# A change to a kernel

A Trainium2 kernel in raw Bass. Each change is traced through the code before it is run; then its result is given, and at the end why.

## The inputs

From the reference program:

~~~python
D_MODEL = 1024
BATCH = 1
SEQ = 1024
DEPTH = 1
DEC_BATCH = 8
DEC_SEQ = 8
PAST_LEN = 256
PAGE_SIZE = 128
HEAD_DIM = 64
N_HEADS = D_MODEL // HEAD_DIM
H_A = (3 * N_HEADS) // 8
G_B = N_HEADS // 4
H_C = N_HEADS - H_A - G_B
W_A = H_A * HEAD_DIM
W_B = G_B * HEAD_DIM
W_C = H_C * HEAD_DIM
MIX_WIDTH = W_A + W_B + W_C
GDN_CONV = 4
GDN_CHUNK = 64
CHUNK = 128
FOX_QBLOCK = 128
D_FF = 2816
FFN_CONV = 3
N_IN = 4 * W_A + 2 * H_A + 2 * W_B + 3 * W_C + H_C
EPS = 1e-6
NEG_INF = -1e30
kernel_name = 'hymba_gdn_gmlp_fox_convffn_step'
~~~

The reference program's inputs, by name, type and shape:

~~~text
x_prompt: float32 [1, 1024, 1024]
x_sample: float32 [8, 8, 1024]
state_gdn_conv: float32 [1, 8, 3, 1152]
state_gdn_S: float32 [1, 8, 6, 64, 64]
cache_fox_k: float32 [1, 20, 128, 6, 64]
cache_fox_v: float32 [1, 20, 128, 6, 64]
cache_fox_logf: float32 [1, 20, 128, 6]
state_ffn_conv: float32 [1, 8, 2, 5632]
page_table: int32 [8, 2]
c_prompt: float32 [1, 1024]
c_sample: float32 [8, 1024]
w_ada: float32 [1, 1024, 6144]
b_ada: float32 [1, 6144]
g_pre_mix: float32 [1, 1024]
g_post_mix: float32 [1, 1024]
g_pre_ffn: float32 [1, 1024]
g_post_ffn: float32 [1, 1024]
w_in: float32 [1, 1024, 3218]
w_out: float32 [1, 1024, 1024]
gdn_conv_w: float32 [1, 4, 1152]
gdn_A_log: float32 [1, 6]
gdn_dt_bias: float32 [1, 6]
gdn_norm_g: float32 [1, 64]
chunk_ln_g: float32 [1, 256]
chunk_ln_b: float32 [1, 256]
chunk_w_s: float32 [1, 4, 128, 128]
chunk_b_s: float32 [1, 4, 128]
fox_f_bias: float32 [1, 6]
w_up: float32 [1, 1024, 5632]
ffn_conv_w: float32 [1, 3, 5632]
w_down: float32 [1, 2816, 1024]
~~~

## The kernel

This version passes the check below. Parts that the changes do not touch are left out, as marked.

~~~python
import math
from contextlib import ExitStack
import concourse.bass as bass
import numpy as np
from concourse import mybir
F32 = mybir.dt.float32
BF16 = mybir.dt.bfloat16
F32R = mybir.dt.float32r
I32 = mybir.dt.int32
ACT = mybir.ActivationFunctionType
ALU = mybir.AluOpType
AX = mybir.AxisListType
P = 128
D = 1024
KD = D // P
SEQ = 1024
NT = SEQ // P
NBATCH = 8
SSEQ = 8
NSAMP = NBATCH * SSEQ
TOK = SEQ + NSAMP
HD = 64
H_A, G_B, H_C = 6, 4, 6
W_A, W_B, W_C = H_A * HD, G_B * HD, H_C * HD
PAIRS = H_A // 2
PAGE = 128
# ... lines 27 to 35 left out
NSEQ = 1 + NBATCH
# ... lines 37 to 46 left out
NEG = -1e30
# ... lines 48 to 54 left out
C_BLK = C_CAUS + SSEQ
C_HALF = C_BLK + NBATCH
# ... lines 57 to 69 stand in the diff
    i, j = np.arange(P)[:, None], np.arange(P)[None, :]
    c[:, C_ID:C_ID + P] = i == j
# ... lines 72 to 78 left out
    for h in range(H_C):
        for q in range(SSEQ):
            r = h * SSEQ + q
            c[r, C_CAUS:C_CAUS + SSEQ] = NEG
# ... lines 83 to 88 left out
    for h in range(H_A):
        for n, terms in enumerate(COMBINED):
# ... lines 91 to 94 left out
COMBINED = (((R_BETA, 1.0),),
            ((R_GC, -1.0), (R_LNK, -0.5)),
# ... lines 97 to 122 stand in the diff
    r[:H_A, 0:SEQ:P] = 0
    r[:, SEQ::SSEQ] = 0
# ... lines 125 to 127 left out
    def __init__(self, eng, sem, base=0):
        self.eng, self.sem, self.base, self.n = eng, sem, base, 0
    def link(self, ins, K=None):
# ... lines 131 to 139 left out
    for sem, n in waits:
# ... lines 141 to 150 left out
    def sem(name, ahead=0):
        taken.append(nc.alloc_semaphore(name=name))
        if ahead:
            nc.sync.sem_inc(taken[-1], ahead)
        return taken[-1]
    return sem
def flat(ap):
    return ap.rearrange("p a n -> p (a n)")
# ... lines 159 to 178 left out
def token_projection(nc, ctx, K):
    with ExitStack() as own:
        sem = stage_semaphores(nc, own)
        sb = lambda n, s, d=F32: own.enter_context(nc.sbuf_tensor(n, s, d))
# ... lines 183 to 185 left out
        FIRST = 4
# ... lines 187 to 228 left out
        whi_set, wlo_d, wlo_p, sumsq, ms_set, r_set, xn_set, x_turned, h_set, h_chain, hi_set, lo_set, z_mm, z_out = (
            sem("tp_" + n) for n in ("whi_set wlo_d wlo_p sumsq ms_set r_set xn_set x_turned h_set h_chain hi_set lo_set "
                                     "z_mm z_out").split())
        ln_chain, ln_var, ln_v, ln_r, vln_set, mix_mm, ob_chain, ob_set, gate_set, half_set, ws_set, cv_out = (
            sem("tp_" + n) for n in "ln_chain ln_var ln_v ln_r vln_set mix_mm ob_chain ob_set gate_set half_set ws_set cv_out".split())
# ... lines 234 to 239 left out
        def _(sp):
# ... lines 241 to 274 left out
            for dst, src in ((gn[:], K.gn_d.broadcast_to([P, HD])), (lng[:], K.lng_d.broadcast_to([P, W_B])),
                             (lnb[:], K.lnb_d.broadcast_to([P, W_B])), (wsT[:], K.wsT_d), (wsT8[:], K.wsT8_d),
                             (bs[:], K.bs_d)):
                sp.dma_start(dst, src).then_inc(small_in, 16)
# ... lines 279 to 283 left out
            for k in range(STEPS):
# ... lines 285 to 303 left out
                if k == STEPS - 4:
                    sp.wait_ge(wlo_d, 4)
                    sp.wait_ge(wlo_p, 7)
                    sp.dma_start(flat(raw[:, 0]), K.w_fm_d[0].rearrange("p k n -> p (k n)")).then_inc(K.w_fm_in, 16)
# ... lines 308 to 324 left out
        def _(pool):
# ... lines 326 to 328 left out
            def norm(t):
# ... lines 330 to 333 left out
                pool.tensor_tensor(ss[0:n, t % 2, 2:3], ss[0:n, t % 2, 1:2], mhalf[0:n], ALU.pow).then_inc(r_set, 1)
# ... lines 335 to 343 left out
            def spread(t):
                n = ROWS[t]
                pool.wait_ge(ln_var, t + 1)
                pool.tensor_scalar(mv[0:n, 2:3], mv[0:n, 1:2], EPS, None, ALU.add).then_inc(ln_v, 1)
                pool.wait_ge(ln_v, t + 1)
                pool.tensor_tensor(mv[0:n, 3:4], mv[0:n, 2:3], mhalf[0:n], ALU.pow).then_inc(ln_r, 1)
            def split(r):
                s, i = r // 4, r % 4
                n = TM_PARTS[s][1]
                pool.wait_ge(whi_set, r + 1)
                pool.tensor_tensor(weights(s)[:, 1, 2 * i:2 * i + 2], raw[:, r % 2, :, 0:n], weights(s)[:, 0, 2 * i:2 * i + 2],
                                   ALU.subtract).then_inc(wlo_p, 1)
# ... lines 356 to 372 left out
        def _(pe):
# ... lines 374 to 390 left out
            def combine(g):
                pe.wait_ge(part_set, g + 1)
                after(pe, comb_out, g)
                pick = K.cst[:, C_SEL9:C_SEL9 + NSEQ]
# ... lines 395 to 416 left out
            def mix(t):
# ... lines 418 to 426 left out
                last.then_inc(mix_mm, 1)
# ... lines 428 to 449 left out
        def _(act):
# ... lines 451 to 453 left out
            def norm(t):
# ... lines 455 to 457 left out
                act.wait_ge(r_set, t + 1)
# ... lines 459 to 463 left out
            def split(r):
                s, i = r // 4, r % 4
                n = TM_PARTS[s][1]
                act.wait_ge(raw_in[r % 2], 16 * (r // 2 + 1))
                if s == 2:
                    act.wait_ge(z_mm, NTT)
                act.activation(weights(s)[:, 0, 2 * i:2 * i + 2], raw[:, r % 2, :, 0:n], ACT.Copy).then_inc(whi_set, 1)
# ... lines 471 to 509 left out
        def _(dve):
# ... lines 511 to 522 left out
            def split(r):
                s, i = r // 4, r % 4
                n = TM_PARTS[s][1]
                dve.wait_ge(whi_set, r + 1)
                dve.tensor_tensor(weights(s)[:, 1, 2 * i:2 * i + 2], raw[:, r % 2, :, 0:n], weights(s)[:, 0, 2 * i:2 * i + 2],
                                  ALU.subtract).then_inc(wlo_d, 1)
# ... lines 529 to 563 left out
            def gated(t):
# ... lines 565 to 568 left out
                dve.wait_ge(mix_mm, t + 1)
# ... lines 570 to 602 left out
def feature_projection(nc, ctx, K):
    with ExitStack() as own:
        sem = stage_semaphores(nc, own)
        sb = lambda n, s, d=F32: own.enter_context(nc.sbuf_tensor(n, s, d))
# ... lines 607 to 635 left out
        sq_set, n_mm, r_set = sem("fp_sq_set"), sem("fp_n_mm"), sem("fp_r_set")
# ... lines 637 to 641 left out
        PIECES = ((0, 512), (512, 512), (SEQ, NSAMP))
# ... lines 643 to 645 left out
        def _(sp):
            sp.dma_start(wf[:, 1], K.w_fm_d[1]).then_inc(w_in[1], 16)
            for dst, src in ((prev[:], K.gprev_d), (cw[:], K.gconv_d), (bias[:], K.bias_d), (reset[32:32 + H_A], K.reset_d[0:H_A]),
                             (reset[64:64 + H_A], K.reset_d[H_A:])):
                sp.dma_start(dst, src).then_inc(small_in, 16)
            sp.dma_start(K.vx[:, 0:NT], K.scr_v[0:SEQ].rearrange("(t p) n -> p t n", p=P)).then_inc(v_in, 16)
            sp.dma_start(K.vx[0:NSAMP, NT], K.scr_v[SEQ:TOK]).then_inc(v_in, 16)
            for i in range(FT):
# ... lines 654 to 663 left out
                if 0 <= a < FT_A:
# ... lines 665 to 668 left out
                    if a < NQK and a % PAIRS == PAIRS - 1:
                        sp.wait_ge(r_set, a + 1)
# ... lines 671 to 687 left out
        def _(pe):
            def norm(g, p):
# ... lines 690 to 693 left out
                else:
                    pe.wait_ge(r_set, 3 * g + 1)
# ... lines 696 to 704 left out
            for i in range(FT):
# ... lines 706 to 710 left out
                for kk in range(KD):
# ... lines 712 to 718 left out
                    if 0 <= t <= NT and kk == 1:
                        if t == 0:
                            pe.wait_ge(row_dve, 10)
                            pe.wait_ge(row_in, 32)
                            pe.wait_ge(r_set, NQK)
# ... lines 724 to 749 left out
            def split(i):
                pool.wait_ge(w_hi_set, i + 1)
                after(pool, fm_mm, i - 1)
                pool.tensor_tensor(w_lo[:, i % 2], K.w_fm_raw if i == 0 else wf[:, i % 2], w_hi[:, i % 2], ALU.subtract)\
                    .then_inc(w_lo_set, 1)
# ... lines 755 to 769 left out
            def split(i):
                if i == 0:
                    act.wait_ge(K.w_fm_in, 16)
                else:
                    act.wait_ge(w_in[i % 2], 16 * (i // 2 + i % 2))
                after(act, fm_mm, i - 1)
                act.activation(w_hi[:, i % 2], K.w_fm_raw if i == 0 else wf[:, i % 2], ACT.Copy).then_inc(w_hi_set, 1)
# ... lines 777 to 838 left out
        def _(dve):
# ... lines 840 to 862 left out
            def norm(g):
                after(dve, r_out, 16 * PAIRS * g)
                for p, (c, w) in enumerate(PIECES):
                    dve.wait_ge(n_mm, 3 * g + p + 1)
                    dve.tensor_scalar(rb[:, c:c + w], N_BANK[p][0:32 * PAIRS, 0:w], EPS, 1.0 if g else float(HD), ALU.add, ALU.mult)\
                        .then_inc(r_set, 1)
# ... lines 869 to 897 left out
def forgetting_attention(nc, ctx, K):
    with ExitStack() as own:
        sem = stage_semaphores(nc, own)
        sb = lambda n, s, d=F32: own.enter_context(nc.sbuf_tensor(n, s, d))
        UNITS = PAIRS * NT
        QC = 2 * P
        SPANS = (0, 3, 1, 2)
        nb = sb("fa_nb", [P, 2, 2, SEQ])
# ... lines 906 to 911 left out
        psT = [own.enter_context(nc.psum_tensor(f"fa_psT{i}", [P, 4, P], F32)) for i in range(2)]
        psO = [own.enter_context(nc.psum_tensor(f"fa_psO{i}", [P, 512], F32)) for i in range(2)]
# ... lines 914 to 933 left out
        FIRST = 2
# ... lines 935 to 944 left out
        group_of = {g[:3]: n for n, g in enumerate(groups)}
# ... lines 946 to 954 left out
        def spread(eng, n):
            u, hh, b, size = groups[n]
            q, i = u // 2, tile_of(u)
            eng.wait_ge(t_mm, n + 1)
            if q >= 2:
                eng.wait_ge(pv_mm, 2 * (q - 2) + hh + 1)
            dst, src = pt[:, hh, q % 2, b:b + size, (i % 2) * P:(i % 2 + 1) * P], psT[n % 2][:, 0:size, :]
            if on_dve[n]:
                eng.tensor_copy(dst, src).then_inc(pt_dve, 1)
            else:
                eng.activation(dst, src, ACT.Copy).then_inc(pt_act, 1)
        def output(eng, q, hh):
            j, m = q // (NT // 2), SPANS[q % (NT // 2)]
            at = rows_of[hh], 5 + j, slice(m * QC, (m + 1) * QC)
            src = psO[hh][rows_of[hh], 0:QC]
            if eng is nc.scalar:
                eng.wait_ge(pv_mm, 2 * q + hh + 1)
                eng.activation(K.h_hi[at], src, ACT.Copy).then_inc(o_act, 1)
            else:
                eng.wait_ge(o_act, 2 * q + hh + 1)
                eng.tensor_tensor(K.h_lo[at], src, K.h_hi[at], ALU.subtract).then_inc(o_dve, 1)
# ... lines 976 to 978 left out
        def _(sp):
# ... lines 980 to 985 left out
            def pages(b):
                k, t = b % 2, SEQ + b * SSEQ
                after(sp, ca_v, b - 1)
                for pg in range(NPAGE):
# ... lines 990 to 993 left out
                    src = K.clf[bass.ds(v, 1)].rearrange("a p n -> (a p) n").unsqueeze(1).broadcast_to([H_C, SSEQ, PAGE])
                    sp.dma_start(dn[:, k, rows], src).then_inc(page_in[k], 16)
# ... lines 996 to 1016 left out
        def _(pe):
# ... lines 1018 to 1087 left out
            for u in range(UNITS + 2):
# ... lines 1089 to 1094 left out
                b, step = divmod(u - FIRST, 3)
# ... lines 1096 to 1098 left out
        def _(act):
# ... lines 1100 to 1114 left out
            for u in range(UNITS + 2):
# ... lines 1116 to 1127 left out
                b, step = divmod(u - FIRST, 3)
# ... lines 1129 to 1135 left out
        def _(dve):
            dve.tensor_copy(c16[:], K.cst[:, C_ID:C_ID + 2 * P]).then_inc(c16_set, 1)
            chain = Chain(dve, at_chain)
            def maximum(u, hh):
# ... lines 1140 to 1146 left out
                if u >= 2:
                    dve.wait_ge(t_mm, group_of[u - 2, hh, i_last(u - 2)] + 1)
# ... lines 1149 to 1153 left out
            def scale(u, hh):
                dve.wait_ge(p_set, 2 * u + hh + 1)
                chain.link(dve.reciprocal(st[:, u % 2, hh, 3:4], st[:, u % 2, hh, 2:3]))
                dve.tensor_scalar(dg[:, u % 2, hh, :], K.ident, st[:, u % 2, hh, 3:4], None, ALU.mult).then_inc(dg_set, 1)
# ... lines 1158 to 1167 left out
            def scale_c(b):
                dve.wait_ge(ca_p, b + 1)
                chain.link(dve.reciprocal(stc[:, 3:4], stc[:, 2:3]))
                dve.tensor_scalar(dgc[:], K.ident[0:R, 0:R], stc[:, 3:4], None, ALU.mult).then_inc(ca_dg, 1)
# ... lines 1172 to 1176 left out
            for u in range(UNITS + 2):
                b, step = divmod(u - FIRST, 3)
# ... lines 1179 to 1202 left out
def delta_rule(nc, ctx, K):
    with ExitStack() as own:
        sem = stage_semaphores(nc, own)
        sb = lambda n, s, d=F32: own.enter_context(nc.sbuf_tensor(n, s, d))
        H, G3, NP, NG = H_A, 3, NT + 1, (NT + 2) // 2
        SEQ_OF = [NT] + list(range(NT))
        SIZE = [NSAMP] + [P] * NT
        START = [t * P for t in SEQ_OF]
        GROUP = [[0]] + [[2 * g - 1, 2 * g] for g in range(1, NG)]
# ... lines 1212 to 1221 stand in the diff
        la = sb("dr_la", [P, 3, 2, H, P])
        ko = sb("dr_ko", [P, NP, H, HD])
        bv = sb("dr_bv", [P, NP, H, HD])
        bm = sb("dr_bm", [96, 2, 16, 16])
        bt = sb("dr_bt", [96, NG, 16, 16])
        btT = sb("dr_btT", [96, 2, 16, 16])
        bx = sb("dr_bx", [96, 256])
        td = sb("dr_td", [P, NP, 2, H, 16])
        T = sb("dr_T", [P, 2, H, P])
        TT = sb("dr_TT", [P, 2, H, P])
        X = sb("dr_X", [P, H, P])
# ... lines 1233 to 1238 left out
        ss = sb("dr_ss", [P, 3, H])
        mhalf = sb("dr_mhalf", [P, H])
# ... lines 1241 to 1248 stand in the diff
        A, B = bank[0:2], bank[2:4]
# ... lines 1250 to 1259 stand in the diff
                                     "o_mm s2_set s_set osb_set sq_set red_set rn_chain rn_set oo_set og_set ot_mm h_set hh_set").split())
        sk_mm, sk_set, pick_set, st_mm, s0_scaled, s0_set, s_out = (
            sem("dr_" + n) for n in "sk_mm sk_set pick_set st_mm s0_scaled s0_set s_out".split())
# ... lines 1263 to 1271 stand in the diff
        def exp_count(i, b):
            return 6 * i + (2, 4, 5, 6)[b]
        def substitute(eng, g, first=0, last=15):
            nb = H * blocks(GROUP[g][0]) * len(GROUP[g])
            k = g % 2
            chain = Chain(eng, sub_chain, 30 * g + 2 * first)
            if first == 0:
                eng.wait_ge(m_in[k], sum(16 * len(GROUP[x]) for x in range(k, g + 1, 2)))
                eng.wait_ge(bt_init, 1 + NG)
            m, w = bm[0:nb, k], bt[0:nb, g]
            for r in range(first, last):
                left, done = 15 - r, r + 1
                x = bx[0:nb, 0:left * done].rearrange("p (t c) -> p t c", t=left)
                rest = w[:, r + 1:16, 0:done]
                chain.link(eng.tensor_tensor(x, m[:, r, r + 1:16].unsqueeze(2).broadcast_to([nb, left, done]),
                                             w[:, r, 0:done].unsqueeze(1).broadcast_to([nb, left, done]), ALU.mult))
                chain.link(eng.tensor_tensor(rest, rest, x, ALU.subtract))
            if last < 15:
                return
# ... lines 1291 to 1299 stand in the diff
                sp.dma_start(stg[:, i % 3, :, 0:n], K.scr_qkv[SEQ_OF[i], :, :, 0:n]).then_inc(g_in[i % 3], 16)
            def store(i):
                n = SIZE[i]
                sp.wait_ge(la_set, 4 * (i + 1))
                for a in range(2):
                    sp.dma_start(K.la_at(i, n, a), la[0:n, i % 3, a, :, 0:n]).then_inc(la_out[i % 3], 16)
            def gather(g):
                after(sp, sub_set, g - 1)
                row = 0
                for i in GROUP[g]:
                    sp.wait_ge(la_out[i % 3], 32 * (i // 3 + 1))
                    nb = H * blocks(i)
                    sp.dma_start(bm[row:row + nb, g % 2], K.la_blocks(i, SIZE[i])).then_inc(m_in[g % 2], 16)
                    row += nb
            def solved(g):
                sp.wait_ge(sub_set, g + 1)
                nb = blocks(GROUP[g][0])
                rows, o = H * nb * len(GROUP[g]), 8 * H * GROUP[g][0]
# ... lines 1318 to 1330 stand in the diff
                    sp.wait_ge(g_mm, 4 * (i + 7))
                    sp.wait_ge(la_out[i % 3], 96)
# ... lines 1333 to 1337 left out
                for a in (1, 0):
                    sp.dma_start(la[0:n, i % 3, a, :, 0:n], K.la_at(i, n, a)).then_inc(la_in[i % 3], 16)
            def gates(i):
                n, c0 = SIZE[i], START[i]
                if i >= 2:
# ... lines 1343 to 1350 stand in the diff
                if i + 3 < NP:
                    load(i + 3)
                if i % 2 == 1:
# ... lines 1354 to 1364 stand in the diff
            for i in range(3, NP):
                again(i)
# ... lines 1367 to 1373 stand in the diff
            sp.wait_ge(s_set, NP)
            sp.dma_start(K.p_S, S[:]).then_inc(s_out, 16)
            sp.wait_ge(s_out, 32)
        @block.gpsimd
        def _(pool):
            pool.memset(parts[:], 0.0).then_inc(p_zero, 1)
            pool.memset(mhalf[:], -0.5).then_inc(init, 1)
            pool.memset(S[:], 0.0).then_inc(s_set, 1)
            pool.memset(bt[:], 0.0).then_inc(bt_init, 1)
            pool.wait_ge(bt_init, 1)
# ... lines 1384 to 1400 stand in the diff
                    after(pool, x_mm, 6 * (i - 2))
                    expand(i, 0).then_inc(ex_set, 1)
                elif step == 1:
                    if i >= 2:
                        pool.wait_ge(vn_mm, i - 1)
                        after(pool, y_mm, 10 * (i - 2))
                    expand(i, 1).then_inc(ex_set, 1)
                else:
                    after(pool, x_mm, 6 * (i - 2) + 2 * (step - 1))
                    masked(i, step - 2)
            def norm(i):
                n = SIZE[i]
# ... lines 1413 to 1416 left out
            def gate(i):
                n = SIZE[i]
# ... lines 1419 to 1430 stand in the diff
                gl = K.gl[:, j, 8:16].unsqueeze(2).broadcast_to([P, NBATCH, HD])
                pool.tensor_tensor(S0[:, j], S0[:, j], gl, ALU.mult).then_inc(s0_scaled, 1)
            for i in range(NP):
                if i:
                    pool.wait_ge(s_set, i)
                    pool.tensor_tensor(S2[:], S[:], K.gl[:, :, i - 1:i].broadcast_to([P, PAIRS, HD]), ALU.mult).then_inc(s2_set, 1)
                    gate(i - 1)
# ... lines 1438 to 1444 stand in the diff
                    substitute(pool, 3)
            gate(NP - 1)
        @block.tensor
        def _(pe):
            def turn_kv(i):
                n = SIZE[i]
                pe.wait_ge(g_in[i % 3], 16 * (i // 3 + 1))
                for w, ps in ((1, bank_k), (2, bank_v)):
                    after(pe, kv_out, 2 * (i - 1) + w)
                    for j in range(PAIRS):
                        last = pe.transpose(ps[0:n, j * P:(j + 1) * P], stg[:, i % 3, w * PAIRS + j, 0:n], K.ident)
                    last.then_inc(kv_mm, 1)
            def mix(p):
                c, w = PIECES[p]
                pe.matmul(mixed_in[p][0:2 * H, 0:w], dc[:, D_MIX:D_MIX + 2 * H], K.rows[:, c:c + w], start=True, stop=True).then_inc(mix_mm, 1)
# ... lines 1460 to 1466 stand in the diff
                    pe.wait_ge(p_hi, (1, 2, 2, 2, 2, 3)[i])
                mask = mk16 if n == P else mk8
                for b, (e, x, nh) in enumerate(BANK):
                    after(pe, la_set, 4 * (i - 1) + b + 1)
                    ps = Q[e, x]
                    pe.matmul(ps[0:n, 0:2 * nh * n], id16[0:n, 0:n], mask[:, 0:2 * nh, :], start=True, stop=False)
                    for y in range(nh):
                        h = 4 * x + 2 * y + e
                        for a in range(2):
                            c = (2 * y + a) * n
                            last = pe.matmul(ps[0:n, c:c + n], sel16[:, 2 * h + a, 0:n], parts[:, c0:c0 + n], start=False,
                                             stop=(y == nh - 1 and a == 1))
                    last.then_inc(e_mm, 1)
            def grams(i):
                n = SIZE[i]
                seen = set()
                for x, y in ((0, 0), (0, 1), (1, 0)):
                    for e in range(2):
                        h, r = 4 * x + 2 * y + e, half[e]
                        b = 2 * x + e
                        if b not in seen:
                            pe.wait_ge(e_set, exp_count(i, b))
# ... lines 1489 to 1491 left out
                        if (x, y) != (0, 0):
                            ins.then_inc(g_mm, 1)
# ... lines 1494 to 1500 stand in the diff
                if i + 1 < NP:
                    turn_kv(i + 1)
                grams(i)
# ... lines 1504 to 1510 stand in the diff
                        pe.wait_ge(la_set, 4 * NP)
                else:
                    pe.wait_ge(ex_set, 4 * p + 4)
                    pe.wait_ge(t_set, 4 * p + 2 * (l - 1) + g + 1)
                for x in range(G3):
                    h = 2 * x + g
                    if l < 2:
                        last = pe.matmul(A[g][:, x * P:(x + 1) * P], ot[:, l, h, :], T[:, i % 2, h, :], start=True, stop=True)
# ... lines 1519 to 1522 left out
            def y_of(i, l, g):
                p = i - 1
                pe.wait_ge(x_set, 6 * p + 2 * l + g + 1)
# ... lines 1526 to 1531 stand in the diff
                        h = 2 * x + g
                        last = pe.matmul(A[g][:, x * P:(x + 1) * P], TT[:, i % 2, h, :], X[:, h, :], start=True, stop=True)
                    last.then_inc(y_mm, 1)
                for x in range(G3):
                    h = 2 * x + g
                    if l < 2:
                        last = pe.matmul(B[g][:, x * P:(x + 1) * P], X[:, h, :], TT[:, i % 2, h, :], start=True, stop=True)
                    else:
                        last = pe.matmul(B[g][0:HD, x * HD:(x + 1) * HD], X[HD:P, h, 0:HD], TT[HD:P, i % 2, h, HD:P],
                                         start=True, stop=True)
                last.then_inc(y_mm, 1)
            def state_products(i):
                n = SIZE[i]
                pe.wait_ge(g_in[i % 3], 16 * ((NP + i) // 3 + 1))
# ... lines 1546 to 1556 left out
            def new_values(i):
                n = SIZE[i]
                ps = C[2] if i else C[3]
                pe.wait_ge(r_set, i + 1)
# ... lines 1561 to 1570 left out
            def outputs(i):
# ... lines 1572 to 1582 left out
                pe.wait_ge(la_in[i % 3], 32 * (i // 3 + 1))
# ... lines 1584 to 1596 left out
            def sample_states():
                pe.wait_ge(s0_in, 16)
                pe.wait_ge(kv_out, 2 * NP)
# ... lines 1600 to 1660 left out
            turn_out(NP - 1)
        @block.scalar
        def _(act):
            def high(p):
                c, w = PIECES[p]
                act.wait_ge(mix_mm, p + 1)
# ... lines 1667 to 1689 stand in the diff
                        h = 4 * x + 2 * y + e
# ... lines 1691 to 1696 stand in the diff
                if l < 2:
                    ins = act.activation(X[:, g::2, :], A[g][:, 0:G3 * P].rearrange("p (h c) -> p h c", h=G3), ACT.Copy)
                else:
                    ins = act.activation(X[HD:P, g::2, 0:HD], A[g][HD:P, 0:G3 * HD].rearrange("p (h c) -> p h c", h=G3), ACT.Copy)
# ... lines 1701 to 1706 left out
            def values(i):
                n = SIZE[i]
# ... lines 1709 to 1712 left out
                act.activation(flat(vn[0:n]), (C[2] if i else C[3])[0:n, 0:W_A], ACT.Copy).then_inc(vn_set, 1)
# ... lines 1714 to 1753 left out
            mixed(NP - 1)
        @block.vector
        def _(dve):
# ... lines 1757 to 1763 stand in the diff
                                  by_head(K.ec[0:n, t, 2 * H:3 * H], n), ALU.mult).then_inc(kv_out, 1)
# ... lines 1765 to 1770 stand in the diff
                    d = la[0:n, i % 3, :, hs, 0:n].rearrange("p a h t -> p h a t")
                    dve.tensor_tensor(d, Q[e, x][0:n, 0:2 * nh * n].rearrange("p (h a t) -> p h a t", h=nh, a=2), d, ALU.mult)\
                        .then_inc(la_set, 1)
            def split(p):
                c, w = PIECES[p]
                after(dve, p_lo, p)
                dve.wait_ge(p_hi, p + 1)
                dve.tensor_tensor(less[:, 0:w], mixed_in[p][0:2 * H, 0:w], parts[0:2 * H, c:c + w], ALU.subtract).then_inc(p_less, 1)
                dve.wait_ge(p_less, p + 1)
                after(dve, p_out, p)
# ... lines 1781 to 1790 stand in the diff
                a, b = (x[g][:, 0:G3 * P].rearrange("p (h c) -> p h c", h=G3) for x in (A, B))
                dve.tensor_tensor(T[:, i % 2, g::2], T[:, i % 2, g::2], a, ALU.subtract).then_inc(t_set, 1)
                dve.wait_ge(y_mm, 10 * p + 4 * l + 2 * g + 2)
                dve.tensor_tensor(TT[:, i % 2, g::2], TT[:, i % 2, g::2], b, ALU.subtract).then_inc(tt_set, 1)
            def residual(i):
                n, t = SIZE[i], SEQ_OF[i]
# ... lines 1797 to 1806 left out
                dve.tensor_tensor(R[0:n], bv[0:n, i], R[0:n], ALU.subtract).then_inc(r_set, 1)
# ... lines 1808 to 1819 left out
            def out(i):
# ... lines 1821 to 1825 left out
                dve.tensor_tensor(flat(osb[0:n]), flat(oq[0:n]), (C[2] if i else C[3])[0:n, 0:W_A], ALU.add).then_inc(osb_set, 1)
# ... lines 1827 to 1836 left out
            def sums(i):
# ... lines 1838 to 1840 left out
                dve.tensor_reduce(ss[0:n, 0], sq[0:n], AX.X, ALU.add).then_inc(red_set, 1)
# ... lines 1842 to 1876 left out
def output_projection(nc, ctx, K):
    with ExitStack() as own:
        sem = stage_semaphores(nc, own)
        sb = lambda n, s, d=F32: own.enter_context(nc.sbuf_tensor(n, s, d))
# ... lines 1881 to 1897 left out
        HK = KD // 2
# ... lines 1899 to 1927 left out
        def _(pool):
            pool.memset(mhalf[:], -0.5).then_inc(half_set, 1)
            pool.wait_ge(half_set, 1)
            def step(t, i):
# ... lines 1932 to 1935 left out
                pool.tensor_tensor(ss[0:n, k, c + 2:c + 3], ss[0:n, k, c + 1:c + 2], mhalf[0:n], ALU.pow)\
                    .then_inc((r_set, r1_set)[i], 1)
# ... lines 1938 to 2044 left out
        def _(dve):
# ... lines 2046 to 2052 left out
            def residual(t):
                n, k = ROWS[t], t % 2
                dve.wait_ge(r_set, t + 1)
# ... lines 2056 to 2082 left out
    for shape in ((9, HALF), (2, TAPS_F - 1 + SEQ), (2, NBATCH, TAPS_F - 1 + SSEQ), (2 * KF, TAPS_F),
                  (2 * KF, NBATCH, TAPS_F - 1), (2 * KF, TAPS_F - 1)):
# ... lines 2085 to 2095 left out
def ffn_up(nc, ctx, K):
    with ExitStack() as own:
        sem = stage_semaphores(nc, own)
        sb = lambda n, s, d=F32: own.enter_context(nc.sbuf_tensor(n, s, d))
        HK = KD // 2
# ... lines 2101 to 2103 left out
        EVEN = ((0, HALF // 2), (HALF // 2, HALF // 2))
        BACK = ((0, PIECE), (PIECE, HALF - PIECE))
# ... lines 2106 to 2110 left out
        SPLIT = {A11: EVEN, S2: EVEN, S1: EVEN, S3: BACK, A12: EVEN, S4: BACK, A22: EVEN}
# ... lines 2112 to 2140 left out
        blocks = a11, a12, a21, a22 = tuple(raw[:, m, HK * k:HK * k + HK] for m in range(2) for k in range(2))
# ... lines 2142 to 2168 left out
        def _(sp):
            def load(j, m, k):
                sp.dma_start(raw[:, m, HK * k:HK * k + HK], K.w_up_d[2 * j + m, :, HK * k:HK * k + HK])\
                    .then_inc(K.w_up_in[2 * m + k], 16)
# ... lines 2173 to 2217 left out
        def _(pe):
# ... lines 2219 to 2239 left out
            def product(q, o, part):
                pe.wait_ge(lo_set, split_at(q + PLAIN, o))
                lane_free(q, o)
                for kk in range(HK):
                    if q == 0 and o in (S1, S2, S3, A22):
                        pe.wait_ge(td, 12 * kk + {S1: 9, S3: 10, S2: 11, A22: 12}[o])
# ... lines 2246 to 2273 left out
        def _(pool):
            for k in range(2):
                pool.memset(zp[:, k, 0:TAPS_F - 1], 0.0).then_inc(zero_set, 1)
            def lo_plain(j, n):
                pool.wait_ge(hi_set, plain_at(j, n))
                pool.tensor_tensor(weights(1, SLOT[j][n]), blocks[n], weights(0, SLOT[j][n]), ALU.subtract).then_inc(lo_set, 1)
            def early_low():
                for n, (o, x) in enumerate(NEXT):
                    pool.wait_ge(K.early_hi, n + 1)
                    pool.tensor_tensor(flat(weights(1, o)), x, flat(weights(0, o)), ALU.subtract).then_inc(K.early_lo, 1)
# ... lines 2284 to 2363 left out
        def _(act):
            act.wait_ge(zero_set, 2)
            def hi_plain(j, n):
# ... lines 2367 to 2369 left out
                act.activation(weights(0, SLOT[j][n]), blocks[n], ACT.Copy).then_inc(hi_set, 1)
# ... lines 2371 to 2381 left out
            def high(c):
                for n, (t, slot, made) in enumerate(((T1, 1, 3), (T3, 0, 5), (T2, 2, 6), (T4, 3, 8))):
                    act.wait_ge(td, 12 * c + made)
                    act.activation(t_hi[:, t, c], tmp[:, slot], ACT.Copy).then_inc(th_set, 1)
            def evict_p1(q):
                act.wait_ge(mm, PROD * q + A11 + 1)
                if q == 0:
                    act.wait_ge(td, 12 * HK)
# ... lines 2390 to 2408 left out
            def first_tap(j, k):
                if j < PLAIN:
# ... lines 2411 to 2413 left out
                    elif k == 0:
                        act.wait_ge(td, 12 * HK)
# ... lines 2416 to 2476 left out
            for o, x in NEXT:
                act.wait_ge(mm, PROD * LASTQ + o + 1)
                act.activation(flat(weights(0, o)), x, ACT.Copy).then_inc(K.early_hi, 1)
        @block.vector
        def _(dve):
            def factors(c):
# ... lines 2483 to 2486 left out
                dve.tensor_tensor(f12, K.h_hi[:, c, HALF:TOK], K.h_lo[:, c, HALF:TOK], ALU.add).then_inc(td, 1)
# ... lines 2488 to 2520 left out
            def ready(q, o):
                dve.wait_ge(mm, PROD * q + o + 1)
# ... lines 2523 to 2586 left out
def ffn_down(nc, ctx, K):
    with ExitStack() as own:
        sem = stage_semaphores(nc, own)
        sb = lambda n, s, d=F32: own.enter_context(nc.sbuf_tensor(n, s, d))
# ... lines 2591 to 2611 left out
        stack = sb("fd_stack", [P, NSAMP])
        S = sb("fd_S", [P, HF, N])
# ... lines 2614 to 2646 left out
        def step(g):
# ... lines 2648 to 2715 left out
        def _(sp):
# ... lines 2717 to 2724 left out
            def load(g):
                p, f, k = step(g)
                if g >= RING:
                    consumed(g - RING)
                for (ring, slot), quad, i, j in loads(g):
                    sp.dma_start(ring[:, k, slot], quad(i, j, f)).then_inc(raw_in[k], 16)
# ... lines 2731 to 3053 left out
def build(nc, A, O):
    K = Kernel()
    with ExitStack() as ctx:
        sb = lambda stack, n, s, d=F32, side="left": stack.enter_context(nc.sbuf_tensor(n, s, d, side=side))
        sem = lambda n: ctx.enter_context(nc.semaphore(n))
        K.x, K.cT, K.w_ada, K.b_ada, K.b_adaT, K.cst_d, K.gpre_d = A["x"], A["cT"], A["w_ada"], A["b_ada"], A["b_adaT"], A["cst"], A["gpre"]
        K.dcst_d = A["dcst"]
        K.w_tm_d, K.gn_d, K.lng_d, K.lnb_d, K.wsT_d, K.wsT8_d, K.bs_d = (A[n] for n in "w_tm gn lng lnb wsT wsT8 bs".split())
        K.w_fm_d, K.gprev_d, K.gconv_d, K.bias_d, K.reset_d = (A[n] for n in "w_fm gprev gconv bias reset".split())
        K.page_table, K.ckT, K.cv, K.clf, K.s0_d = (A[n] for n in "page_table ckT cv clf s0".split())
        K.w_out_d, K.gpost_d, K.w_up_d, K.fprev_d, K.fconv_d, K.w_down_d = (
            A[n] for n in "w_out gpost w_up fprev fconv w_down".split())
        K.y, K.v_out, K.chunk_v, K.p_gconv, K.s_gconv, K.k_out, K.logf_out, K.p_S, K.s_S, K.p_fconv, K.s_fconv = (
            O[n] for n in "y v chunk_v p_gconv s_gconv k logf p_S s_S p_fconv s_fconv".split())
        K.scr = nc.dram_tensor("scr_mod", (NSEQ, 6 * D), F32).ap()
        K.scr_x = nc.dram_tensor("scr_x1", (TOK, D), F32).ap()
        K.scr_tok = nc.dram_tensor("scr_tok", (TOK, W_A + W_B), F32).ap()
        K.scr_qkv = nc.dram_tensor("scr_qkv", (NT + 1, P, FT_A, P), F32).ap()
        scr_la = nc.dram_tensor("scr_la", (NT + 1, H_A * (P * P + P)), F32).ap()
        scr_lq = nc.dram_tensor("scr_lq", (NT + 1, P, H_A * P), F32).ap()
        K.la_at = lambda i, n, a: (head_squares(scr_la[i], n) if a else
                                   scr_lq[i, 0:n, 0:H_A * n].rearrange("s (h t) -> s h t", t=n))
        K.la_blocks = lambda i, n: diagonal_blocks(scr_la[i], n)
        K.scr_T = nc.dram_tensor("scr_T", (2, NT + 1, 8 * H_A, 256), F32).ap()
        K.scr_v = nc.dram_tensor("scr_v", (TOK, W_C), F32).ap()
        K.scr_nd = nc.dram_tensor("scr_nd", (H_C, SEQ), F32).ap()
        K.scr_y = nc.dram_tensor("scr_y", (KF, P, TOK), F32).ap()
        K.cst_in = sem("cst_in")
        K.y_kept = [sem(f"y_kept{k}") for k in range(2)]
# ... lines 3083 to 3123 left out
def diagonal_blocks(ap, n):
    step = 16 * n + 16
# ... lines 3126 to 3132 left out
def kernel(**inputs):
# ... lines 3134 to 3152 left out
    before = lambda s: np.ascontiguousarray(s.reshape(*s.shape[:2], -1, P).transpose(3, 2, 0, 1))
    arrays = {
# ... lines 3155 to 3164 left out
        "wsT8": np.tile(ws[:, :SSEQ, :SSEQ].transpose(2, 0, 1), (NBATCH, 1, NBATCH)),
# ... lines 3166 to 3183 left out
    for name, shape in OUTS.items():
# ... lines 3185 to 3205 left out
~~~

## The check

Each version is built for the chip and then run in the instruction-level simulator with its race detector on. The run must end, and the outputs must be finite and agree with the reference within bounds. A version can fail by a data race, a semaphore race, a deadlock, NaN or inf, wrong values, a read of memory that it has not written, or a refusal by the build. The simulator fills memory that was never written with NaN and refuses most reads of bytes that still belong to an earlier tile.

## Change 1, to the kernel above

~~~diff
--- before.py
+++ after.py
@@ -57,13 +57,15 @@
 C_COMB = C_HALF + 32
 C_SEL9 = C_COMB + 5 * H_A
 C_END = C_SEL9 + NSEQ
-D_SEL = 0
-D_LVL = D_SEL + 2 * H_A * P
-D_BD = D_LVL + 2 * P
-D_MASK = D_BD + P
+D_ID = 0
+D_MASK = D_ID + P // 2
 D_MASK8 = D_MASK + 2 * P
 D_MIX = D_MASK8 + 2 * NSAMP
-D_END = D_MIX + 2 * H_A
+D_LVL = D_MIX + 2 * H_A
+D_BD = D_LVL + 2 * P
+D_SEL = D_BD + P
+D_END = D_SEL + H_A * P
+D_ROOM = D_SEL
 def constants():
     c = np.zeros((P, C_END), np.float32)
     c[:, C_MASK:C_MASK + P] = np.where(np.arange(P)[None, :] <= np.arange(P)[:, None], 0.0, NEG)
@@ -97,26 +99,32 @@
             ((R_GC, 1.0), (R_LNB, 1.0), (R_LNK, -0.5)),
             ((R_GC, 1.0), (R_LNQ, -0.5)),
             ((R_REST, 1.0), (R_LNK, -0.5)))
+def pairs_of_halves(v):
+    u = np.ascontiguousarray(v, np.float32).reshape(v.shape[0], -1).view(np.uint32)
+    u = (u + 0x7fff + ((u >> 16) & 1)) >> 16
+    return np.ascontiguousarray(u.astype(np.uint16)).view(np.float32)
 def delta_constants():
     c = np.zeros((P, D_END), np.float32)
     i, j = np.arange(P)[:, None], np.arange(P)[None, :]
+    select = np.zeros((P, 2 * H_A, P), np.float32)
     for h in range(H_A):
         for a, terms in enumerate((COMBINED[3], COMBINED[2])):
             for q in range(3):
-                o = D_SEL + (2 * h + a) * P
-                c[32 * q + 2 * h + a, o:o + P] = 1
+                select[32 * q + 2 * h + a, 2 * h + a] = 1
             for r, w in terms:
                 c[r + h, D_MIX + 2 * h + a] = w
+    c[:, D_SEL:D_END] = pairs_of_halves(select)
     for n in range(2):
         s = 16 << n
         c[:, D_LVL + n * P:D_LVL + (n + 1) * P] = ((j // s) % 2 == 1) & (i // s == j // s - 1)
     c[:, D_BD:D_BD + P] = i // 16 == j // 16
-    c[:, D_MASK:D_MASK + P] = np.where(j >= i, 0.0, NEG)
-    c[:, D_MASK + P:D_MASK + 2 * P] = np.where(j > i, 0.0, NEG)
+    c[:, D_ID:D_MASK] = pairs_of_halves(i == j)
+    masks = [np.where(j >= i, 0.0, NEG), np.where(j > i, 0.0, NEG)]
+    c[:, D_MASK:D_MASK8] = pairs_of_halves(np.stack(masks + masks, 1))
     i, j = i[:NSAMP], j[:, :NSAMP]
     same = i // SSEQ == j // SSEQ
-    c[:NSAMP, D_MASK8:D_MASK8 + NSAMP] = np.where((j >= i) & same, 0.0, NEG)
-    c[:NSAMP, D_MASK8 + NSAMP:D_MASK8 + 2 * NSAMP] = np.where((j > i) & same, 0.0, NEG)
+    masks = [np.where((j >= i) & same, 0.0, NEG), np.where((j > i) & same, 0.0, NEG)]
+    c[:NSAMP, D_MASK8:D_MIX] = pairs_of_halves(np.stack(masks + masks, 1))
     return c
 def reset_rows():
     r = np.ones((2 * H_A, TOK), np.float32)
@@ -1212,10 +1220,10 @@
         BANK = ((0, 0, 2), (1, 0, 2), (0, 1, 1), (1, 1, 1))
         SPLIT = 64 + 2 * H
         PIECES = ((SEQ, NSAMP), (0, 512), (512, 512))
-        dc = sb("dr_cst", [P, D_END])
-        id16 = sb("dr_id16", [P, P], BF16)
-        mk16 = sb("dr_mk16", [P, 4, P], BF16)
-        mk8 = sb("dr_mk8", [NSAMP, 4, NSAMP], BF16)
+        dc = sb("dr_cst", [P, D_ROOM + 2 * NBATCH * HD + PAIRS * 2 * NSAMP])
+        id16 = dc[:, D_ID:D_MASK].bitcast(BF16)
+        mk16 = dc[:, D_MASK:D_MASK8].bitcast(BF16).rearrange("p (x t) -> p x t", x=4)
+        mk8 = dc[0:NSAMP, D_MASK8:D_MIX].bitcast(BF16).rearrange("p (x t) -> p x t", x=4)
         parts = sb("dr_parts", [SPLIT, TOK], BF16)
         mid = sb("dr_mid", [2 * H, 512], BF16)
         stg = sb("dr_stg", [P, 3, FT_A, P])
@@ -1241,8 +1249,8 @@
         S = sb("dr_S", [P, PAIRS, HD])
         S2 = K.w_raw[:].rearrange("p a b n -> p (a b n)")[:, PAIRS * NBATCH * HD:PAIRS * (NBATCH + 1) * HD].rearrange("p (j d) -> p j d", j=PAIRS)
         S0 = K.w_raw[:].rearrange("p a b n -> p (a b n)")[:, 0:PAIRS * NBATCH * HD].rearrange("p (j b d) -> p j b d", j=PAIRS, b=NBATCH)
-        pick = dc[0:NSAMP, D_SEL:D_SEL + 2 * NBATCH * HD].rearrange("p (w b d) -> p w b d", w=2, b=NBATCH)
-        kqT = dc[:, D_SEL + 2 * NBATCH * HD:D_SEL + 2 * NBATCH * HD + PAIRS * 2 * NSAMP].rearrange("p (j w t) -> p j w t", j=PAIRS, w=2)
+        pick = dc[0:NSAMP, D_ROOM:D_ROOM + 2 * NBATCH * HD].rearrange("p (w b d) -> p w b d", w=2, b=NBATCH)
+        kqT = dc[:, D_ROOM + 2 * NBATCH * HD:D_ROOM + 2 * NBATCH * HD + PAIRS * 2 * NSAMP].rearrange("p (j w t) -> p j w t", j=PAIRS, w=2)
         bank = [own.enter_context(nc.psum_tensor(f"dr_ps{i}", [P, 512], F32)) for i in range(8)]
         Q = {(0, 0): bank[0], (1, 0): bank[1], (0, 1): bank[2], (1, 1): bank[3]}
         bank_k, bank_v = bank[4], bank[5]
@@ -1250,10 +1258,10 @@
         mixed_in = (bank[0], bank[6], bank[7])
         sel16 = flat(X[0:SPLIT]).bitcast(BF16).rearrange("p (x t) -> p x t", x=2 * H)
         less = flat(T[0:2 * H, 1])
-        mix_mm, sel_set, p_hi, p_less, p_mid, p_lo, p_out, p_zero = (sem("dr_" + n) for n in "mix_mm sel_set p_hi p_less p_mid p_lo p_out p_zero".split())
+        mix_mm, p_hi, p_less, p_mid, p_lo, p_out, p_zero = (sem("dr_" + n) for n in "mix_mm p_hi p_less p_mid p_lo p_out p_zero".split())
         C = bank[4:8]
-        (dc_in, s0_in, init, m16_set, kv_mm, kv_out, e_mm, e_set, g_mm, la_set, sub_chain, sub_set, bt_init) = (
-            sem("dr_" + n) for n in "dc_in s0_in init m16_set kv_mm kv_out e_mm e_set g_mm la_set sub_chain sub_set bt_init".split())
+        (dc_in, sel_in, lvl_in, s0_in, init, kv_mm, kv_out, e_mm, e_set, g_mm, la_set, sub_chain, sub_set, bt_init) = (
+            sem("dr_" + n) for n in "dc_in sel_in lvl_in s0_in init kv_mm kv_out e_mm e_set g_mm la_set sub_chain sub_set bt_init".split())
         (ex_set, ex0_set, x_mm, x_set, y_mm, t_set, tt_set, tt6_set, kq_mm, r_set, r_chain, oq_set, vn_mm, vn_set, s_mm, o_mm,
          s2_set, s_set, osb_set, sq_set, red_set, rn_chain, rn_set, oo_set, og_set, ot_mm, h_set, hh_set) = (
             sem("dr_" + n) for n in ("ex_set ex0_set x_mm x_set y_mm t_set tt_set tt6_set kq_mm r_set r_chain oq_set vn_mm vn_set s_mm "
@@ -1263,9 +1271,8 @@
         g_in, la_out, la_in = ([sem(f"dr_{n}{k}") for k in range(3)] for n in ("g_in", "la_out", "la_in"))
         m_in, tok_in = ([sem(f"dr_{n}{k}") for k in range(2)] for n in ("m_in", "tok_in"))
         t_out = [sem(f"dr_t_out{g}") for g in range(NG)]
-        td_in = [sem(f"dr_td_in{g}") for g in range(NG)]
+        td_in = [sem(f"dr_td_in{i}") for i in range(NP)]
         half = [slice(0, HD), slice(HD, P)]
-        group_of = {i: g for g, members in enumerate(GROUP) for i in members}
         block = own.enter_context(nc.Block())
         def blocks(i):
             return SIZE[i] // 16
@@ -1291,9 +1298,15 @@
             if g >= 2:
                 eng.wait_ge(t_out[g - 2], 32)
             eng.tensor_copy(btT[0:nb, k].rearrange("p r c -> p c r"), w).then_inc(sub_set, 1)
+        def spread(eng, g):
+            eng.wait_ge(t_out[g], 32)
+            for i in GROUP[g]:
+                n, nb = SIZE[i], blocks(i)
+                for w in range(2):
+                    src = K.scr_T[w, i, 0:H * nb].rearrange("(h b) (r c) -> h b r c", h=H, r=16)
+                    eng.dma_start(td[0:n, i, w], src.rearrange("h b r c -> (b r) h c")).then_inc(td_in[i], 16)
         @block.sync
         def _(sp):
-            sp.dma_start(dc[:], K.dcst_d).then_inc(dc_in, 16)
             def load(i):
                 n, c0 = SIZE[i], START[i]
                 after(sp, g_mm, 4 * (i - 2))
@@ -1318,13 +1331,6 @@
                 for w in range(2):
                     sp.dma_start(K.scr_T[w].rearrange("i q x -> (i q) x")[o:o + rows], (bt[0:rows, g], btT[0:rows, g % 2])[w].rearrange("p r c -> p (r c)"))\
                         .then_inc(t_out[g], 16)
-            def spread(g):
-                sp.wait_ge(t_out[g], 32)
-                for i in GROUP[g]:
-                    n, nb = SIZE[i], blocks(i)
-                    for w in range(2):
-                        src = K.scr_T[w, i, 0:H * nb].rearrange("(h b) (r c) -> h b r c", h=H, r=16)
-                        sp.dma_start(td[0:n, i, w], src.rearrange("h b r c -> (b r) h c")).then_inc(td_in[g], 16)
             def again(i):
                 n, c0 = SIZE[i], START[i]
                 if i < 3:
@@ -1343,8 +1349,12 @@
                     sp.wait_ge(ot_mm, i - 1)
                     sp.wait_ge(og_set, i - 1)
                 sp.dma_start(tok[0:n, i % 2], K.scr_tok[c0:c0 + n]).then_inc(tok_in[i % 2], 16)
-            for i in range(3):
-                load(i)
+            sp.dma_start(dc[:, 0:D_LVL], K.dcst_d[:, 0:D_LVL]).then_inc(dc_in, 16)
+            load(0)
+            sp.dma_start(flat(X[0:SPLIT]), K.dcst_d[0:SPLIT, D_SEL:D_END]).then_inc(sel_in, 16)
+            load(1)
+            sp.dma_start(dc[:, D_LVL:D_ROOM], K.dcst_d[:, D_LVL:D_ROOM]).then_inc(lvl_in, 16)
+            load(2)
             sp.dma_start(S0[:], K.s0_d).then_inc(s0_in, 16)
             for i in range(NP):
                 store(i)
@@ -1354,11 +1364,11 @@
                     gather((i - 1) // 2)
                 if i >= 4 and i % 2 == 0:
                     solved((i - 4) // 2)
-                if i >= 5 and i % 2 == 1:
-                    spread((i - 5) // 2)
+                if i == 5:
+                    spread(sp, 0)
                 if i >= 6:
                     again(i - 6)
-            spread(2)
+            spread(sp, 2)
             gather(4)
             gates(0)
             gates(1)
@@ -1367,7 +1377,7 @@
                 gates(i - 1)
                 if i in (3, 4):
                     solved(i)
-                    spread(i)
+                    spread(sp, i)
             gates(NP - 1)
             sp.wait_ge(s0_set, PAIRS)
             sp.dma_start(K.s_S, S0[:]).then_inc(s_out, 16)
@@ -1384,17 +1394,20 @@
             for g in range(NG):
                 pool.memset(bt[:, g].rearrange("p r c -> p (r c)")[:, 0:256:17], 1.0).then_inc(bt_init, 1)
             pool.wait_ge(init, 1)
-            pool.wait_ge(dc_in, 16)
+            pool.wait_ge(lvl_in, 16)
             def expand(i, w):
                 n, nb = SIZE[i], blocks(i)
                 dst = (T, TT)[w][0:n, i % 2, :, 0:n].rearrange("p h (b c) -> p h b c", c=16)
                 src = td[0:n, i, w].unsqueeze(2).broadcast_to([n, H, nb, 16])
                 mask = dc[0:n, D_BD:D_BD + n].rearrange("p (b c) -> p b c", c=16).unsqueeze(1).broadcast_to([n, H, nb, 16])
-                pool.wait_ge(td_in[group_of[i]], 32 * len(GROUP[group_of[i]]))
+                pool.wait_ge(td_in[i], 32)
                 return pool.tensor_tensor(dst, src, mask, ALU.mult)
             def masked(i, l):
                 mask = dc[:, D_LVL + l * P:D_LVL + (l + 1) * P].unsqueeze(1).broadcast_to([P, H, P])
-                pool.wait_ge(la_in[i % 3], 32 * (i // 3 + 1))
+                if i == 1:
+                    pool.wait_ge(la_set, 8)
+                else:
+                    pool.wait_ge(la_in[i % 3], 32 * (i // 3 + 1))
                 pool.tensor_tensor(ot[:, l], la[:, i % 3, 1], mask, ALU.mult).then_inc(ex_set, 1)
             def ready(i, step):
                 if step == 0:
@@ -1419,12 +1432,15 @@
                 pool.wait_ge(oo_set, i + 1)
                 pool.wait_ge(tok_in[i % 2], 16 * (i // 2 + 1))
                 pool.tensor_tensor(flat(oo[0:n]), flat(oo[0:n]), tok[0:n, i % 2, 0:W_A], ALU.mult).then_inc(og_set, 1)
+            masked(1, 0)
+            masked(1, 1)
             for g in range(3):
                 substitute(pool, g)
+            ready(1, 0)
+            ready(1, 1)
             expand(0, 1).then_inc(ex0_set, 1)
-            for step in range(4):
-                ready(1, step)
             pool.wait_ge(s0_in, 16)
+            pool.wait_ge(r_set, 1)
             for j in range(PAIRS):
                 if j == 0:
                     pool.wait_ge(sk_mm, 1)
@@ -1438,7 +1454,7 @@
                 if i in (1, 2):
                     substitute(pool, 4, *((0, 5), (5, 15))[i - 1])
                 if i + 2 < NP:
-                    for step in range(4):
+                    for step in (0, 2, 1, 3):
                         ready(i + 2, step)
                 norm(i)
                 if i == 0:
@@ -1460,7 +1476,7 @@
             def decays(i):
                 n, c0 = SIZE[i], START[i]
                 if i == 0:
-                    pe.wait_ge(sel_set, 1)
+                    pe.wait_ge(sel_in, 16)
                 if i in (0, 1, 5):
                     pe.wait_ge(p_out, (1, 2, 2, 2, 2, 3)[i])
                     pe.wait_ge(p_lo, (1, 2, 2, 2, 2, 3)[i])
@@ -1494,7 +1510,6 @@
             pe.wait_ge(dc_in, 16)
             for p in range(3):
                 mix(p)
-            pe.wait_ge(m16_set, 1)
             turn_kv(0)
             for i in range(NP):
                 decays(i)
@@ -1504,7 +1519,7 @@
             def x_of(i, l, g):
                 p = i - 1
                 if l == 0:
-                    pe.wait_ge(ex_set, 4 * p + 3)
+                    pe.wait_ge(ex_set, 4 * p + 2 if p else 3)
                     if p:
                         pe.wait_ge(x_set, 6 * (p - 1) + 4 + g + 1)
                     else:
@@ -1526,6 +1541,7 @@
                 if l:
                     pe.wait_ge(tt_set, 4 * p + 2 * (l - 1) + g + 1)
                 else:
+                    pe.wait_ge(ex_set, 4 * p + 3 if p else 4)
                     after(pe, tt6_set, 2 * (p - 1) + g + 1)
                 if l < 2:
                     for x in range(G3):
@@ -1667,23 +1683,16 @@
                 if p == 0:
                     act.wait_ge(p_zero, 1)
                 act.activation(parts[0:2 * H, c:c + w], mixed_in[p][0:2 * H, 0:w], ACT.Copy).then_inc(p_hi, 1)
+            def middle(p):
+                c, w = PIECES[p]
                 act.wait_ge(p_mid, p + 1)
                 act.activation(parts[32:32 + 2 * H, c:c + w], mid[:, 0:w], ACT.Copy).then_inc(p_out, 1)
-            act.wait_ge(dc_in, 16)
-            act.activation(id16[:], K.ident, ACT.Copy)
-            act.activation(mk16[:, 0:2], dc[:, D_MASK:D_MASK + 2 * P].rearrange("p (a t) -> p a t", a=2), ACT.Copy)
-            act.activation(mk16[:, 2:4], dc[:, D_MASK:D_MASK + 2 * P].rearrange("p (a t) -> p a t", a=2), ACT.Copy)
-            act.activation(mk8[:, 0:2], dc[0:NSAMP, D_MASK8:D_MASK8 + 2 * NSAMP].rearrange("p (a t) -> p a t", a=2), ACT.Copy)
-            act.activation(mk8[:, 2:4], dc[0:NSAMP, D_MASK8:D_MASK8 + 2 * NSAMP].rearrange("p (a t) -> p a t", a=2), ACT.Copy)\
-                .then_inc(m16_set, 1)
-            high(0)
-            act.activation(sel16[:], dc[0:SPLIT, D_SEL:D_SEL + 2 * H * P].rearrange("p (x t) -> p x t", x=2 * H), ACT.Copy).then_inc(sel_set, 1)
-            high(1)
-            high(2)
-            for i in range(NP):
+            def decayed(i):
                 n, t = SIZE[i], SEQ_OF[i]
                 if i >= 3:
                     act.wait_ge(la_out[i % 3], 32 * (i // 3))
+                if i == 4:
+                    act.wait_ge(ex_set, 2)
                 for b, (e, x, nh) in enumerate(BANK):
                     act.wait_ge(e_mm, 4 * i + b + 1)
                     for y in range(nh):
@@ -1691,6 +1700,18 @@
                         act.activation(la[0:n, i % 3, :, h, 0:n],
                                        Q[e, x][0:n, 2 * y * n:2 * (y + 1) * n].rearrange("p (a t) -> p a t", a=2), ACT.Exp,
                                        bias=K.tm[0:n, t, H + h:H + h + 1]).then_inc(e_set, 1)
+            high(0)
+            middle(0)
+            high(1)
+            decayed(0)
+            middle(1)
+            decayed(1)
+            high(2)
+            decayed(2)
+            middle(2)
+            for i in range(3, NP):
+                decayed(i)
+            spread(act, 1)
             def x_out(i, l, g):
                 p = i - 1
                 act.wait_ge(x_mm, 6 * p + 2 * l + g + 1)
@@ -1757,7 +1778,7 @@
             rc = Chain(dve, r_chain)
             def by_head(ap, n):
                 return ap.unsqueeze(2).broadcast_to([n, H, HD])
-            def prepare(i):
+            def keys(i):
                 n, t = SIZE[i], SEQ_OF[i]
                 dve.wait_ge(kv_mm, 2 * i + 1)
                 dve.tensor_tensor(ko[0:n, i], bank_k[0:n, 0:W_A].rearrange("p (h d) -> p h d", h=H),
@@ -1765,6 +1786,8 @@
                 dve.wait_ge(kv_mm, 2 * i + 2)
                 dve.tensor_tensor(bv[0:n, i], bank_v[0:n, 0:W_A].rearrange("p (h d) -> p h d", h=H),
                                   by_head(K.tm[0:n, t, 0:H], n), ALU.mult).then_inc(kv_out, 1)
+            def decayed(i):
+                n = SIZE[i]
                 for b, (e, x, nh) in enumerate(BANK):
                     dve.wait_ge(g_mm, 4 * i + b + 1)
                     hs = slice(4 * x + e, 4 * x + 2 * nh, 2)
@@ -1781,10 +1804,15 @@
                 dve.tensor_copy(mid[:, 0:w], less[:, 0:w]).then_inc(p_mid, 1)
                 dve.wait_ge(p_mid, p + 1)
                 dve.tensor_tensor(parts[64:SPLIT, c:c + w], less[:, 0:w], mid[:, 0:w], ALU.subtract).then_inc(p_lo, 1)
-            for p in range(3):
-                split(p)
+            split(0)
+            keys(0)
+            split(1)
             for i in range(NP):
-                prepare(i)
+                decayed(i)
+                if i + 1 < NP:
+                    keys(i + 1)
+                if i == 1:
+                    split(2)
             def t_of(i, l, g):
                 p = i - 1
                 dve.wait_ge(y_mm, 10 * p + 4 * l + 2 * g + 1)
~~~

### Trace

1. The diff, hunk by hunk.
 - Constants: new `dc` column map. D_ID 0, D_MASK 64, D_MASK8 320, D_MIX 448, D_LVL 460, D_BD 716, D_SEL = D_ROOM 844, D_END 1612.
 - `pairs_of_halves` packs bf16 pairs on the host; `select`, identity and masks use it.
 - `dc` becomes 2252 columns wide; `id16`, `mk16`, `mk8` become views of it; `pick` starts at D_ROOM, with `kqT` behind it.
 - Semaphores: `sel_set`, `m16_set` go; `sel_in`, `lvl_in` come; `td_in` goes from 5 to 9; `group_of` goes.
 - SP: `spread` takes an engine; the constants arrive in three DMAs; group 1's spread moves to ACT.
 - Pool: `masked(1, ·)` comes first and waits on `la_set`; `ready` order is (0,2,1,3); a wait on `r_set` is added.
 - PE: `sel_in` wait, new `ex_set` counts.
 - ACT: copies removed, `high` split from `middle`, `decayed` interleaved. DVE: `prepare` split into `keys` and `decayed`, with `split` interleaved.

2. Packing sizes. `select` is (128,12,128): 1536 halves, 768 words, and D_END − D_SEL = 6·128 = 768. Identity: 64 words for columns 0..63. Masks: 4·128 halves = 256 words for 64..319. Small masks: 4·64 halves = 128 words for 320..447. `np.stack(masks + masks, 1)` gives (≥,>,≥,>), the order the removed copies built. Are values kept? `u + 0x7fff + ((u >> 16) & 1)` rounds to nearest even, and neither 0, 1 nor −1e30 becomes a NaN pair. All fits.

3. Views. `dc[:, D_MASK:D_MASK8].bitcast(BF16)` is 512 halves, cut as x=4, t=128; `mk8` is 256 as 4×64. The PE use `mask[:, 0:2 * nh, :]` and `id16[0:n, 0:n]` keep their shapes and dtype. `sel16` views X[0:76], 768 words, filled by `flat(X[0:SPLIT])` from rows 0..75; the highest selector row is 64+11 = 75. Stationary and moving operands are both bf16 in SBUF, as before.

4. Who writes before each read? PE has `pe.wait_ge(dc_in, 16)` before `mix`, and that DMA covers columns 0..459, so D_ID, both masks and D_MIX are present. `decays(0)` waits `sel_in` 16. Pool waits `lvl_in` 16, which covers 460..843, so D_LVL and D_BD. `pick` and `kqT` (844..2251) get no DMA now; their writers are left out. Their old bytes held selector ones, so a reader relying on them would have had junk already; no printed line reads them unwritten.

5. X reuse. DMA writes X, PE reads it in the decays, and ACT's `x_out` overwrites after `x_mm`. The Trainium skill's TensorE page has matmuls complete in program order, so an `x_mm` increment follows all decay matmuls. Closed by `act.wait_ge(x_mm, ...)`.

6. Does the new ACT/DVE interleave block? ACT: high0, middle0, high1, decayed0, middle1, decayed1, high2, decayed2, middle2. DVE: split0, keys0, split1, decayed0, keys1, decayed1, keys2, split2, decayed2.
 - split0 needs `p_hi` 1; middle0 needs `p_mid` 1.
 - split1 needs `p_hi` 2 and `p_out` 1: high1 and middle0 are both earlier than decayed0.
 - PE `turn_kv(1)` needs `kv_out` 1, 2: keys0. `decays(1)` needs `p_out` 2, from middle1, whose `p_mid` 2 comes from split1. Satisfied.
 - `turn_kv(2)` needs keys1, issued after decayed0, whose `g_mm` 4 comes from grams(0). grams(0) follows `turn_kv(1)`, not `turn_kv(2)`.
 - split2 needs `p_hi` 3 after ACT decayed1, whose `e_mm` 8 comes from decays(1). `decays(5)` needs the third counts, well after.
 - Last trip: keys(8) follows decayed(7); grams(7) follows `turn_kv(8)`, which needs keys(7). No cycle.

7. Does bank 7 stay safe while split2 is late? Piece 2 sits in bank[7], read by high2 and split2. During the decay loop PE writes banks 4, 5 and, in the printed decay lines, 0..3. `decays(5)` waits `p_lo` 3, after split2, so any use of C[3] after the loop is ordered. Bank 0 is released by `p_lo` 1 before `decays(0)`. `parts` columns 512..1023 are written while PE reads 0..511: disjoint. `less` lies in T[0:12, 1]; `expand(1,0)` waits `td_in[1]`, issued by ACT after all decays. Ordered.

8. `masked(1, l)` now reads la slot 1 in place at `la_set` 8, which is chunks 0 and 1 complete. Is slot 1 overwritten meanwhile? Chunk 4 is next: ACT has `if i == 4: act.wait_ge(ex_set, 2)`, and the first two `ex_set` increments are exactly these two reads. `la_out[1]` ≥ 32 covers the store. The bytes equal those a reload through `K.la_at` would give. `ot`'s declaration is left out, so an alias of it is not judged here.

9. `ex_set` arithmetic. Chunk 1: masked0 = 1, masked1 = 2, expand0 = 3, expand1 = 4. `x_of` at p=0 waits 3 and `y_of` waits 4. For p ≥ 1: expand0, masked0, expand1, masked1. `x_of` l=0 waits 4p+2, `y_of` l=0 waits 4p+3, and l ≥ 1 waits 4p+4. At p=8 the final count is 36. Every operand is covered; DVE touches TT only after `y_mm`.

10. Does order (0,2,1,3) stall Pool? `ready(2,2)` waits `x_mm` 2 and `la_in[2]` 32, both from chunk 1 matmuls and `again(2)`; neither needs chunk 2's expand1. Step 1 waits `vn_mm`, as before. The same holds at i=8 (`x_mm` 38, chunk 7). No cycle.

11. Spreads. Each `td_in[i]` receives two DMAs, 32, and `expand` waits 32. ACT's `spread(act, 1)` waits `t_out[1]` 32 from `solved(1)` at SP i=6, after `sub_set` 2. Pool reaches `substitute(1)` and `(2)` before `expand(1,0)`. Up to `store(8)` SP does not need ACT past decayed: `store(8)` needs `la_set` 36 only, and ACT's decayed(8) needs `la_out[2]` 64, from store(5). ACT may issue DMAs (HWDGE).

12. The added `pool.wait_ge(r_set, 1)`: can `residual(0)` depend on later Pool work? Chunk 1's expansions and `expand(0,1)` are already issued, and the printed `new_values` waits `r_set` itself. The full PE and DVE order near `residual(0)` is left out. A chunk 0 residual takes the unscaled S0, so nothing printed sends it behind `s0_scaled`.

13. Removed names: no printed line of `delta_rule` still uses `group_of`, `m16_set` or `sel_set`. SBUF shrinks. Four net semaphores are added.

14. Weighing. No printed line yields a fault. The riskiest new access is Pool's in-place read of la slot 1 against chunk 4's exponentials, closed by `act.wait_ge(ex_set, 2)`. What remains is the unseen order around the `r_set` wait and the unseen `ot`. The forecast is that the version passes.

Verdict before the run: it passes the check (chance of passing: 80 in 100).

### Result

The version failed with a data race.

~~~text
RaceCondition: Single-core race (core 0)
READ(dr_la) without proper synchronization with prior op WRITE(dr_la) that updates dr_la_in1 to 16, but this READ only waited on dr_la_in1 >= 0. The prior op is SDMA packets on HWDGE queue of SP (qSPDynamicHW) engines 0,1,2,3,4,5,6,7,8,9,10,11,12,13,14,15 (#265 on engine 0).
Prior Instruction I-6219 :  SP DMACopy out=[dt.float32@dr_la_set+2304:[[4608, 128], [128, 6], [1, 128]]] in=[dt.float32@scr_la_set+99072:[[128, 128], [16512, 6], [1, 128]]] queue=qSPDynamicHW mode=Copy oob_is_err=True cce_op=AluOpType.bypass single_packet=False ant_dge_precooked=True  update:S[dr_la_in1]+=16
Current Instruction I-7340 :  PE Matmult wait:S[dr_t_set]>=3 out=[dt.float32@dr_ps0_set+32768:[[512, 64], [1, 64]]] in=[dt.float32@dr_T_set+768:[[1536, 64], [1, 64]], dt.float32@dr_la_set+2368:[[4608, 64], [1, 64]]] start_tensor_calc=True stop_tensor_calc=True tile_size=(64, 64) tile_position=(0, 64) 
~~~

## Trying a fix

The message sets a PE Matmult that reads `la` against an SP copy out of `scr_la` that raises `dr_la_in1` to 16; the reader waited on that semaphore only for >= 0. One slot of `la` is 2·6·128 = 1536 elements, so the write at 2304 is slot 1, a = 1, the first copy of `again(1)`. The read at 2368 starts 64 columns later. With 64 by 64 tiles and `dr_t_set` >= 3 = 4·0 + 2·(2 − 1) + 0 + 1, it is `x_of(1, 2, 0)`, which takes the undivided block straight from `la`. Before the change, `masked(1, l)` waited `la_in[1]` 32 and PE inherited that through `ex_set`. Its new `la_set` 8 wait drops it; step 8 checked only Pool's reads. PE needs 32 before this read. Waiting in Pool would delay work that does not need the reload. Later chunks keep the `la_in` wait in `masked`, and `outputs` has its own.

~~~diff
--- before.py
+++ after.py
@@ -1527,4 +1527,6 @@
                 else:
                     pe.wait_ge(ex_set, 4 * p + 4)
+                    if i == 1 and l == 2:
+                        pe.wait_ge(la_in[1], 32)
                     pe.wait_ge(t_set, 4 * p + 2 * (l - 1) + g + 1)
                 for x in range(G3):
~~~

Both copies of `again(1)` then land before the third level of chunk 1 reads slot 1, for both values of g. The copies depend on `g_mm` 32 and `la_out[1]` 96, all from the decay loop that PE has already issued, so no cycle appears. `outputs(1)` waits for the same 32 later on PE, so the count is reachable. The remaining risk is a fault hidden behind this one, in the unseen `ot` or around the Pool wait on `r_set`. Chance of passing: 85 in 100.

The patched version passed the check.

The pass confirms that level 2 of chunk 1 lacked only the order after its reload; the patched version was not run on a chip. The sentence before the run that names only `g_mm` and `la_out[1]` leaves out SP's own order: `again(1)` also stands behind `spread(sp, 0)`, `solved(1)` and `gather(3)`. Their printed waits rest on Pool's first two `substitute` calls, which come before chunk 1's expansions, so they add no cycle. The patch cures the fault. It keeps the early masks, the three constant loads and the new interleave, and gives up only a start of that level before the reload has landed, a start that was never safe. The other printed readers of reloaded slots, `masked` for later chunks and `outputs`, have their own waits.

## Why change 1 failed

The deciding rule comes from the Trainium skill's DMA page: all of a DMA's data is known to have landed only at the full completion count, so a reader is safe once it is ordered after that count, by its own wait or through another engine. Before the change `masked(1, l)` took that count in Pool, and the `ex_set` increments that followed passed it on to PE. Without it PE could read chunk 7's block, the last that slot 1 had held, or a half-written block. The same order is missing on a chip, so the values could be wrong there as well (not run).

The trace in hindsight. Step 8 accepted the early masks after asking "Is slot 1 overwritten meanwhile?" for Pool's own read. Step 9 then closed with "Every operand is covered" after counting `ex_set` alone. Neither asked what else the removed wait had ordered.

The printed code pointed there. `masked` fills only `ot[:, 0]` and `ot[:, 1]`, and the printed `x_of` matmul uses `ot[:, l, h, :]` under `if l < 2`. Level 2 therefore has no masked copy, and `la` is the likely source of its block, with `again(1)` refilling that slot. The lines of `x_of` that hold the level 2 matmul are left out; the message is what shows that it reads `la`. `la_set` 36 does not order the reload either.

The sentence in step 14 calling Pool's in-place read the riskiest access is wrong for the same reason: that read is guarded, and PE's later one was not until the patched version. Step 9's "At p=8 the final count is 36" is a slip too, though it hides no fault: chunks 1 to 8 raise `ex_set` four times each, so p ends at 7 and the count at 32.

To carry over. When a wait on a DMA's semaphore is replaced by an earlier event in one engine, check every consumer that got that order second-hand through the engine's own semaphore, especially one that reads the reloaded buffer directly rather than the copy.
